# A change to a kernel

A Trainium2 kernel in raw Bass. Each change is traced through the code before it is run; then its result is given, and at the end why.

## The inputs

From the reference program:

~~~python
D_MODEL = 1024
BATCH = 1
SEQ = 512
DEPTH = 1
D_RNN = 1024
N_RNN_BLOCKS = 8
RNN_BLOCK = D_RNN // N_RNN_BLOCKS
CONV_WIDTH = 4
LRU_C = 8.0
HEAD_DIM = 64
N_Q_HEADS = 16
N_KV_HEADS = 4
Q_PER_KV = N_Q_HEADS // N_KV_HEADS
D_ATTN = N_Q_HEADS * HEAD_DIM
D_KV = N_KV_HEADS * HEAD_DIM
WINDOW = 128
BLOCK = 128
ROPE_DIM = HEAD_DIM // 4
ROPE_THETA = 500000.0
NORM_EPS = 1e-6
OFF_RNN_X = 0
OFF_RNN_G = OFF_RNN_X + D_RNN
OFF_Q = OFF_RNN_G + D_RNN
OFF_K = OFF_Q + D_ATTN
OFF_V = OFF_K + D_KV
OFF_ATTN_G = OFF_V + D_KV
OFF_MERGE_R = OFF_ATTN_G + D_ATTN
OFF_MERGE_A = OFF_MERGE_R + D_MODEL
D_IN = OFF_MERGE_A + D_MODEL
DEPTH_2 = 2
N_MIXERS = 2
N_HEADS = 16
GROUP = N_HEADS // N_KV_HEADS
IDX_HEADS = 8
IDX_DIM = 64
TOPK_MAX = 256
Q_BLOCK = 128
ROPE_THETA_2 = 10000.0
CONV_WIDTH_2 = 3
FFN_HIDDEN = int(math.ceil(8 * D_MODEL / 3 / 256) * 256)
N_A = (DEPTH_2 + 1) // 2
N_B = DEPTH_2 // 2
Q_COLS = N_HEADS * HEAD_DIM
K_COLS = N_KV_HEADS * HEAD_DIM
KI_COLS = IDX_DIM
def setup_inputs(seed=0):
    out = dict(first_inputs(seed))
    for name, value in second_inputs(seed + 1).items():
        if name != "x":
            out[name + "_2"] = value
    return out
def setup_inputs(seed=0):
    import zlib
    import numpy as np
    out = dict(_drawn_inputs(seed))
    spreads = {}
    factors = {'norm_g': 7.012,
     'conv_b': 3.225,
     'lru_b_a': 8.0,
     'lru_b_x': 8.0,
     'attn_sinks': 8.0,
     'norm1_g_2': 4.044,
     'norm2_g_2': 6.439,
     'attn_q_norm_g_2': 8.0,
     'attn_k_norm_g_2': 8.0,
     'idx_k_ln_g_2': 8.0,
     'idx_k_ln_b_2': 8.0}
    for name, (base, spread) in spreads.items():
        noise = np.random.default_rng([zlib.crc32(name.encode()), seed]).standard_normal(out[name].shape)
        drawn = base * np.exp(spread * noise) if base else spread * noise
        out[name] = __import__('jax').numpy.asarray(drawn.astype(out[name].dtype))
    for name, factor in factors.items():
        out[name] = (out[name] * factor).astype(out[name].dtype)
    return out
~~~

## The kernel

This version passes the check below. Parts that the changes do not touch are left out, as marked.

~~~python
from contextlib import ExitStack, contextmanager
import math
import numpy as np
import concourse.bass as bass
from concourse import mybir
F32 = mybir.dt.float32
F32R = mybir.dt.float32r
I32 = mybir.dt.int32
ACT = mybir.ActivationFunctionType
ALU = mybir.AluOpType
AXX = mybir.AxisListType.X
P = 128
S = 512
KC = 8
NB = S // P
# ... lines 16 to 18 left out
TILE = KC * P
HALF = TILE // 2
# ... lines 21 to 26 left out
NRL = 5
# ... lines 28 to 64 left out
def first_rope_tables():
    half = 8
    freq = (500000.0 ** (-np.arange(0, 2 * half, 2, dtype=np.float64) / (2 * half))).astype(np.float32)
    ang = (np.arange(S, dtype=np.float32)[:, None] * freq[None, :]).astype(np.float64)
    cos, sin = np.ones((P, S), np.float32), np.zeros((P, S), np.float32)
    for head in (0, HD):
        cos[head:head + 2 * half] = np.concatenate([np.cos(ang), np.cos(ang)], 1).T
        sin[head:head + 2 * half] = np.concatenate([-np.sin(ang), np.sin(ang)], 1).T
# ... lines 73 to 110 left out
T_WO = T_MA + 16
T_QKV2 = T_WO + 8
T_AO2 = T_QKV2 + 17
# ... lines 114 to 124 left out
class Tile:
    def __init__(self, t0, i=0):
        self.t0, self.i = t0, i
        self.n = i * 4 + t0
        self.slot = t0 % 4
        self.turn = i + t0 // 4
        self.bank = t0 % 2
        self.uses = i * 2 + t0 // 2
    def next(self):
        return Tile(self.t0 + 1, self.i)
class Tally:
    def __init__(self, sem):
        self.sem, self.n = sem, 0
    def up(self, instruction, by=1):
# ... lines 139 to 150 left out
def ds(at, n):
    return slice(at, at + n) if isinstance(at, int) else bass.ds(at, n)
# ... lines 153 to 156 left out
def build(nc, x, stream, ada, crow, lru_w, prm, cst, rope1, pos, out):
    with ExitStack() as ctx:
# ... lines 159 to 170 left out
        U = at("U", BIG, unit[3])
# ... lines 172 to 176 left out
        Q = at("Q", BIG, unit[5])
        YA_hi = at("YA_hi", BIG, unit[5], F32R)
        I = at("I", BIG, unit[6])
# ... lines 180 to 184 left out
        QI = at("QI", 4 * S, unit[3])
# ... lines 186 to 188 left out
        RL = at("RL", NRL * S, unit[6] + S * 8)
        WORK = at("WORK", S, unit[6] + S * 28)
        SCALL = at("SCALL", 3 * S, unit[7])
# ... lines 192 to 194 left out
        ZC = at("ZC", BIG, unit[3])
        B_hi = at("B_hi", BIG, unit[4], F32R)
        B_lo = at("B_lo", BIG, unit[5], F32R)
        RAW = at("RAW", 4 * TILE)
        W_hi = at("W_hi", 4 * HALF, dt=F32R)
        W_lo = at("W_lo", 4 * HALF, dt=F32R)
# ... lines 201 to 218 left out
        WI = at("WI", NB * 8, sb1 + S * 8)
        XC = at("XC", S, sb1 + S * 12)
        SQ = at("SQ", 2 * S, unit[7] + S * 24)
        QR = at("QR", 3 * S, unit[4])
# ... lines 223 to 238 left out
        SPR = at("SPR", 4 * P, sb1)
        YT = at("YT", 2 * P)
        LQ = G1
        assert cursor[0] <= nc.sbuf_usable_end, (cursor[0], nc.sbuf_usable_end)
        ps = [ctx.enter_context(nc.psum_tensor(f"bank{b}", [P, S], F32)) for b in range(8)]
        def sem(name):
            return ctx.enter_context(nc.semaphore(name))
        consts_in, prm_in, lru_in, pos_in = sem("consts_in"), sem("prm_in"), sem("lru_in"), sem("pos_in")
        x_in = [sem(f"x_in{k}") for k in range(4)]
        rope_in = sem("rope_in")
        raw_in = [sem(f"raw_in{k}") for k in range(4)]
        ada_in = [sem(f"ada_in{k}") for k in range(4)]
        out_done = sem("out_done")
        hi_done, lo_done, used = sem("hi_done"), sem("lo_done"), sem("used")
        bank_free = [sem("bank_free0"), sem("bank_free1")]
        ada_used, mod_cols = sem("ada_used"), sem("mod_cols")
        crow_in, crow_done = sem("crow_in"), sem("crow_done")
        dve_chain, pool_chain = sem("dve_chain"), sem("pool_chain")
        prm_done = sem("prm_done")
        x_new, sq_done, ss_step = sem("x_new"), sem("sq_done"), sem("ss_step")
        var_done, root_done, rinv_done = sem("var_done"), sem("root_done"), sem("rinv_done")
        stat_mm, t1_done, h_hi_done, h_lo_done = sem("stat_mm"), sem("t1_done"), sem("h_hi_done"), sem("h_lo_done")
        x_final = sem("x_final")
        ones_done = sem("ones_done")
        u_done, gate_mm, gate_out = sem("u_done"), sem("gate_mm"), sem("gate_out")
        b2_done, root_b = sem("b2_done"), sem("root_b")
        ta_done, iu_done, states_done = sem("ta_done"), sem("iu_done"), sem("states_done")
        qraw, rot_mm, rope_done, v_done = sem("qraw"), sem("rot_mm"), sem("rope_done"), sem("v_done")
        x1_zero, half_in = sem("x1_zero"), [sem(f"half_in{k}") for k in range(3)]
        head_in, head_sq = sem("head_in"), sem("head_sq")
        ki_raw, ki_centred, ki_copy, ki_sq = sem("ki_raw"), sem("ki_centred"), sem("ki_copy"), sem("ki_sq")
        ki_normed, ki_rot, ki_done = sem("ki_normed"), sem("ki_rot"), sem("ki_done")
        kcol_mm, krinv, krow_mm, krow_used, k_sum, kd_done = (sem(n) for n in (
# ... lines 272 to 278 stand in the diff
        fn_done, prod_done, a_hi_done, a_lo_done = sem("fn_done"), sem("prod_done"), sem("a_hi_done"), sem("a_lo_done")
        ga_done = sem("ga_done")
        qk_mm, ttr_done, negm_done = sem("qk_mm"), sem("ttr_done"), sem("negm_done")
        exp_done, norm_done = sem("exp_done"), sem("norm_done")
        pt_mm, pt_out, pv_mm, yt_out = sem("pt_mm"), sem("pt_out"), sem("pv_mm"), sem("yt_out")
        pt_dve = sem("pt_dve")
        recip_done, spread_mm, spread_out = sem("recip_done"), sem("spread_mm"), sem("spread_out")
        yy_done, y_hi_done, y_lo_done = sem("yy_done"), sem("y_hi_done"), sem("y_lo_done")
        def cs(name):
            a, n = CST[name]
            return CS[:, a:a + n]
        def pr(name, j=0, n=1):
            a, _ = PRM[name]
            return PR[:, ds(j + a, n)]
        def ch(t, j, n=S):
            return t[:, ds(j * S, n)]
        SPN = COL[:, 0:8]
        def gcol(layer, which, j):
            return COL[:, ds(j + (24 + 16 * layer + 8 * which), 1)]
        def mod(layer, m, j):
            return MOD[:, ds(j + (48 * layer + 8 * m), 1)]
        def q_scale(n, head):
            c = 64 + (head // 2) * 8 + 2 * n + head % 2
            return VQ[:, c:c + 1]
        def q_minus(n, g):
            return VQ[:, 128 + 16 * g:128 + 16 * g + 16].rearrange("p (c t k) -> p c t k", c=2, t=4)[:, :, n, :]
        STEPS = att_steps(1) + att_steps(2)
        PT_COUNT = [0]
        for _, _, ks in STEPS:
            PT_COUNT.append(PT_COUNT[-1] + len(ks))
        def PT_OUT(s):
            return PT_COUNT[s] if s <= 28 else PT_COUNT[28] + 2 * (s - 28)
        block = ctx.enter_context(nc.Block())
        @block.sync
        def _(sp):
            def raw(tile, waits=True):
                if waits:
                    sp.wait_ge(lo_done, (tile.n - 3) * 2)
                sp.dma_start(RAW[:, tile.slot * TILE:(tile.slot + 1) * TILE],
                             stream[ds(tile.n, 1), :, :].rearrange("a p c -> (a p) c")).then_inc(raw_in[tile.slot], 16)
            def ada_load(a_static, a, waits=True):
                if waits:
                    sp.wait_ge(ada_used, a - 3)
                slot = a_static % 4
                sp.dma_start(AW[:, slot * ADA_W:(slot + 1) * ADA_W],
                             ada[ds(a, 1), :, :].rearrange("a p c -> (a p) c")).then_inc(ada_in[slot], 16)
# ... lines 325 to 351 left out
            for t in range(0, T_FFN0):
                if t == T_QKV2 + 13:
# ... lines 354 to 381 left out
        def _(pe):
            def linear(tile, hi, lo, chunks=KC, first=None, between=None, own=True):
                dst = ps[tile.bank][:]
# ... lines 385 to 387 left out
                for half in range(2):
                    sl = (2 * tile.slot + half) % 4
                    pe.wait_ge(lo_done, tile.n * 2 + (half + 1))
                    ks = range(4 * half, min(4 * half + 4, chunks))
                    for k in ks:
                        if first is not None:
                            pe.wait_ge(*first(k))
                        c = sl * HALF + (k % 4) * P
                        wh, wl = W_hi[:, c:c + P], W_lo[:, c:c + P]
                        pe.matmul(dst, wh, ch(hi, k), start=(k == 0), stop=False)
                        pe.matmul(dst, wh, ch(lo, k), start=False, stop=False)
                        mm = pe.matmul(dst, wl, ch(hi, k), start=False, stop=(k == chunks - 1))
# ... lines 400 to 403 left out
            def values(tile, between=None):
# ... lines 405 to 407 left out
                hi2, lo2 = (t[:, :].rearrange("p (t c) -> p t c", t=2) for t in (W_hi, W_lo))
                for k in range(KC):
                    if k % 4 == 0:
                        pe.wait_ge(lo_done, nxt.n * 2 + (k // 4 + 1))
                    c = (k // 4) * HALF + (k % 4) * P
                    wh, wl = hi2[:, :, c:c + P], lo2[:, :, c:c + P]
                    for n in range(NB):
                        dst = ps[n // 2][:, (n % 2) * 256:(n % 2 + 1) * 256].rearrange("p (t c) -> p t c", t=2)
                        hh, hl = (t[:, k * S + n * P:k * S + (n + 1) * P] for t in (H_hi, H_lo))
                        pe.matmul(dst, hh, wh, start=(k == 0 and n % 2 == 0), stop=False, skip_group_check=True)
                        pe.matmul(dst, hh, wl, start=False, stop=False, skip_group_check=True)
                        mm = pe.matmul(dst, hl, wh, start=False, stop=(k == KC - 1), skip_group_check=True)
# ... lines 420 to 423 left out
            def linear_pair(t0, idx, bank=PAIR_BANK):
# ... lines 425 to 427 left out
                for k in range(KC):
                    if k % 4 == 0:
                        pe.wait_ge(lo_done, b.n * 2 + k // 4 + 1)
                    pe.wait_ge(h_hi_done, 8 * idx + k + 1)
                    at = [((2 * tile.slot + k // 4) % 4) * HALF + (k % 4) * P for tile in (a, b)]
                    for dst, c in zip((ps[bank], ps[b.bank]), at):
                        pe.matmul(dst[:], W_hi[:, c:c + P], ch(H_hi, k), start=(k == 0), stop=False)
                        pe.matmul(dst[:], W_lo[:, c:c + P], ch(H_hi, k), start=False, stop=False)
                    pe.wait_ge(h_lo_done, 8 * idx + k + 1)
                    mm = pe.matmul(ps[bank][:], W_hi[:, at[0]:at[0] + P], ch(H_lo, k), start=False, stop=(k == 7))
                    if k % 4 == 3:
                        mm.then_inc(used, 1)
                    mm = pe.matmul(ps[b.bank][:], W_hi[:, at[1]:at[1] + P], ch(H_lo, k), start=False, stop=(k == 7))
# ... lines 441 to 455 left out
            def busy(n, tile):
# ... lines 457 to 459 left out
                else:
                    pe.wait_ge(lo_done, tile.n * 2 + 1)
                    at = 2 * tile.slot % 4 * HALF
                    w, moving = W_hi[:, at:at + P], W_hi[:, at:at + S]
                for _ in range(n):
                    pe.matmul(ps[7][:], w, moving, start=True, stop=True)
            def busy_heads(n):
                pe.wait_ge(lo_done, T_AO2 * 2 + 1)
                at = 2 * (T_AO2 % 4) % 4 * HALF
                for _ in range(n):
                    pe.matmul(ps[4][:, 2 * P:4 * P], W_hi[:, at:at + P], W_hi[:, at:at + 2 * P], start=True, stop=True)
# ... lines 471 to 490 left out
            def qk(s, heads=range(4)):
                g, n, keys = STEPS[s]
                w = len(keys) * P
                for h in heads:
                    m = 4 * (s - 16) + h
                    half, chunk = h % 2, 2 * g + h // 2
                    if s < 16:
                        dst = ps[2 + half][:, (h // 2) * 256:(h // 2) * 256 + w]
                        if s and h == 0:
                            pe.wait_ge(ttr_done, 4 * s)
                    else:
                        dst = ps[QK_BANK(s, h)][:, 0:w]
                        if s > 16:
                            pe.wait_ge(ttr_done, 64 + m - 3)
                    rows = slice(64 * half, 64 * half + 64)
                    k0 = KD_AT(g, half) + keys[0] * P
                    mm = pe.matmul(dst, Q[rows, chunk * S + n * P:chunk * S + (n + 1) * P],
# ... lines 508 to 621 left out
            busy(5, Tile(T_QKV2))
            square_sums(2, (ch(SQ, 0), ch(SQ, 1)), True)
            busy(6, Tile(T_QKV2))
# ... lines 625 to 627 left out
            busy(3, Tile(T_QKV2))
# ... lines 629 to 646 left out
            def index(n, k):
# ... lines 648 to 655 left out
                for h in (2 * chunk, 2 * chunk + 1):
                    u = IDX_UNIT(n, h)
                    if u >= 2 and (n > 1 or chunk % 2 == 0):
                        pe.wait_ge(relu_done, u - 1)
                    rows, w = slice(64 * (h % 2), 64 * (h % 2) + 64), (n + 1) * P
# ... lines 661 to 712 left out
            def in_q(c):
                def body(k):
# ... lines 715 to 721 left out
                    if c == 7 and k == 5:
                        pe.wait_ge(kd_across, 64)
                        pe.wait_ge(krow_used, 3)
                        pe.wait_ge(relu_done, IDX_UNITS)
# ... lines 726 to 735 left out
            linear_pair(T_QKV2, 1)
            for c, body in enumerate((in_qi1, in_qi2, in_qi3, in_k0, in_k1)):
                linear(Tile(T_QKV2 + 2 + c), H_hi, H_lo, between=body, own=c > 0)
            index(1, 7)
            values(Tile(T_QKV2 + 7), between=in_values)
            head_rows(2)
            for c in range(8):
                if c == 5:
                    pe.wait_ge(x_new, 16)
                linear(Tile(T_QKV2 + 9 + c), H_hi, H_lo, between=in_q(c))
# ... lines 746 to 811 left out
        def _(act):
            def split_hi(tile, halves=range(2), fn=ACT.Copy):
                act.wait_ge(raw_in[tile.slot], tile.turn * 16 + 16)
                for half in halves:
                    sl = (2 * tile.slot + half) % 4
                    if not (isinstance(tile.n, int) and 2 * tile.n + half < 4):
                        act.wait_ge(used, tile.n * 2 + (half - 3))
                    c = tile.slot * TILE + half * HALF
                    act.activation(W_hi[:, sl * HALF:(sl + 1) * HALF], RAW[:, c:c + HALF], fn).then_inc(hi_done, 1)
# ... lines 821 to 840 left out
            def gate_fn(tile, fn, p, dst=None):
# ... lines 842 to 844 left out
                par = p % 2 if isinstance(p, int) else dst
                act.activation(ch(G1, par), ps[tile.bank][:], fn).then_inc(fn_done, 1)
            def product_hi(dst, p, par):
                act.wait_ge(prod_done, p + 1)
                act.copy(dst, ch(Y2, par)).then_inc(a_hi_done, 1)
# ... lines 850 to 870 left out
            def evac1(c):
# ... lines 872 to 877 left out
                act.sem_inc(bank_free[tile.bank], 1)
# ... lines 879 to 882 left out
            def tanh_exp(j):
                act.wait_ge(prm_done, 4)
                act.activation(ch(T, j), ch(R, j), ACT.Tanh, scale=SPN[:, j:j + 1]).then_inc(ta_done, 1)
                act.wait_ge(ta_done, 3 * j + 1)
                act.activation(ch(R, j), ch(R, j), ACT.Exp, scale=COL[:, 72 + j:73 + j]).then_inc(ta_done, 1)
# ... lines 888 to 905 left out
            def values_out(tile, v):
# ... lines 907 to 909 left out
                for b in range(2):
                    act.wait_ge(v_done, v + b + 1)
                    act.sem_inc(bank_free[b], 1)
# ... lines 913 to 917 left out
            def exps(s):
# ... lines 919 to 923 left out
                for h in range(4):
# ... lines 925 to 928 left out
                    else:
                        act.activation(SB[:, a:a + w], SB[:, a:a + w], ACT.Exp, bias=SM[:, m + 4 + h:m + 5 + h],
                                       scale=q_scale(n, 4 * g + h),
# ... lines 932 to 960 left out
            def ga_out(t, j):
# ... lines 962 to 966 left out
                act.sem_inc(bank_free[t % 2], 1)
# ... lines 968 to 973 left out
            def fn_free(t):
                fn_count[0] += 1
                act.wait_ge(fn_done, fn_count[0])
                act.sem_inc(bank_free[t % 2], 1)
# ... lines 978 to 1012 left out
            def pair_body(t0, i, fn, p0, dst_hi, b0, behind_norm=False):
                for q in range(2):
# ... lines 1015 to 1026 left out
                    act.sem_inc(bank_free[ga.bank], 1)
# ... lines 1028 to 1033 left out
            for k in range(KC):
# ... lines 1035 to 1041 left out
                act.activation(ch(SQ, 1), ch(X, k), ACT.Square, scale=pr("final_g", k)).then_inc(sq_done, 1)
# ... lines 1043 to 1050 left out
            norm_hi(1, lambda k: mod(0, 0, k), Tile(T_QKV2 + 2))
            def index_keys_out():
                tile = Tile(T_QKV2)
# ... lines 1054 to 1058 left out
                act.sem_inc(bank_free[tile.bank], 1)
            def index_keys_centred():
# ... lines 1061 to 1064 left out
                act.copy(WI[:, :], ps[5][:, 0:32]).then_inc(wi_done, 1)
            def head_out(c, i, gain=None):
                tile = Tile(T_QKV2 + c)
                ready(tile)
                if gain is not None:
                    q = i - 4
                    if q == 0:
                        act.wait_ge(kcol_mm, 1)
                    elif q >= 2:
                        if q < 4:
                            act.wait_ge(kcol_mm, q)
                        else:
                            act.wait_ge(qcol_mm, q - 3)
                    if i < 13:
                        act.activation(ch(SQ, q % 2), ps[tile.bank][:], ACT.Square).then_inc(head_sq, 1)
                if i >= 3:
                    act.wait_ge(rope_done, 10 + i - 2)
                if gain is None:
                    ins = act.copy(ch(QN, (i + 1) % 3), ps[tile.bank][:])
                else:
                    ins = act.mul(ch(QN, (i + 1) % 3), ps[tile.bank][:], pr(gain))
                ins.then_inc(head_in, 1)
                if i == 13:
                    act.activation(ch(SQ, q % 2), ps[tile.bank][:], ACT.Square).then_inc(head_sq, 1)
                act.wait_ge(head_in, i + 1)
                if gain is not None:
                    act.wait_ge(head_sq, i - 3)
                act.sem_inc(bank_free[tile.bank], 1)
            def relu(u):
                act.wait_ge(idx_mm, u + 1)
                if u >= NRL:
                    act.wait_ge(relu_used, u - NRL + 1)
# ... lines 1097 to 1102 stand in the diff
            split_hi(Tile(T_QKV2 + 3))
            index_keys_centred()
            for c in (2, 3, 4):
                if c > 2:
                    split_hi(Tile(T_QKV2 + c + 1))
                head_out(c, c - 1)
            split_hi(Tile(T_QKV2 + 6))
            head_out(5, 4, "k_g")
            split_hi(Tile(T_QKV2 + 7))
            relu(0)
            split_hi(Tile(T_QKV2 + 8), (0,))
            relu(1)
            head_out(6, 5, "k_g")
            relu(2)
            relu(3)
            split_hi(Tile(T_QKV2 + 8), (1,))
            for u in range(4, 9):
                relu(u)
            split_hi(Tile(T_QKV2 + 9), (0,))
            for u in range(9, 12):
                relu(u)
            values_out(Tile(T_QKV2 + 7), 2)
            split_hi(Tile(T_QKV2 + 9), (1,))
            for c in range(9, 17):
                split_hi(Tile(T_QKV2 + c + 1))
# ... lines 1128 to 1133 stand in the diff
                if s < 31 and s != 27:
                    exps(s + 1)
                if s == 27:
                    probs_out(s, (0, 1))
                spread_copy(s)
                probs_out(s, (2,) if s == 27 else None)
                if s > 17:
                    heads_hi(s - 2)
                if s == 27:
                    exps(s + 1)
            heads_hi(30)
            heads_hi(31)
            def residual_squares(t0, c0):
                for k in range(KC):
                    split_hi(Tile(t0 + k + 1))
                    if k == 7:
                        split_hi(Tile(t0 + 9))
                    act.wait_ge(x_new, c0 - 8 + k + 1)
                    square(k, c0 + k)
            residual_squares(T_AO2, 24)
            root(3, 1)
            norm_hi(2, lambda k: mod(0, 3, k), Tile(T_FFN0 + 2))
            def ffn(t_first, layer, pairs0, c0):
                pn = pairs0
                for kind, t0, bodies, _ in ffn_parts(t_first, layer):
                    if kind[0] == "gu":
                        if kind[1] == 0:
                            pair_body(t0, 0, ACT.Silu, pn, A_hi[0], pn, True)
                        with act.Fori(1 if kind[1] == 0 else 0, bodies) as i:
                            pair_body(t0, i, ACT.Silu, pn, A_hi[kind[1] % 2], pn)
                        pn += 2 * bodies
                    elif kind[1] < 2:
# ... lines 1166 to 1176 left out
            pair_body(T_CONV, 0, ACT.Copy, 24 + 22, None, 24 + 22, True)
            with act.Fori(1, 4) as i:
                pair_body(T_CONV, i, ACT.Copy, 24 + 22, None, 24 + 22)
# ... lines 1180 to 1192 left out
                        pair_body(t0, 0, ACT.Silu, pn, A_hi[0], fnn, True)
                    with act.Fori(1 if kind[1] == 0 else 0, bodies) as i:
                        pair_body(t0, i, ACT.Silu, pn, A_hi[kind[1] % 2], fnn)
                    pn += 2 * bodies
                    fnn += 2 * bodies
                elif kind[1] < 2:
                    with act.Fori(0, bodies) as i:
                        for q in range(4):
                            split_hi(Tile(t0 + q + 1, i))
                else:
                    for q in range(7):
                        split_hi(Tile(t0 + q + 1))
        @block.gpsimd
        def _(pool):
            pool.memset(YA_hi[:, 0:S].bitcast(F32), 1.0).then_inc(ones_done, 1)
            pool.memset(HALF_NEG[:, 0:1], -0.5).then_inc(pool_chain, 1)
            for x in QX1[:2]:
                pool.memset(x[:, :], 0.0).then_inc(pool_chain, 1)
            pool.memset(QX1[2][:, :], 0.0).then_inc(x1_zero, 1)
            pool.wait_ge(pool_chain, 3)
            for j in range(KC):
                pool.wait_ge(gate_out, 2 * KC)
                pool.wait_ge(u_done, j + 1)
                pool.tensor_tensor(ch(I, j), ch(I, j), ch(U, j), ALU.mult).then_inc(iu_done, 1)
            def power(i):
                pool.wait_ge(head_var, i + 1)
                if i < 3:
                    v, r = VK[:, 24 * i:24 * i + 8], VK[:, 24 * i + 8:24 * i + 16]
                else:
                    c, n = Q_PARTS[i - 3]
                    v, r = VQ[:, 64 + c:64 + c + n], VQ[:, c:c + n]
                pool.tensor_tensor(r, v, HALF_NEG[:, 0:1].to_broadcast([P, r.shape[1]]), ALU.pow).then_inc(head_pow, 1)
# ... lines 1225 to 1237 stand in the diff
                    pool.wait_ge(relu_used, u + 1)
                    pool.tensor_tensor(dst[:, w - P:w], dst[:, w - P:w], cs("mask_diag"), ALU.add).then_inc(sum_step, 1)
            def times_cosine(i):
# ... lines 1241 to 1251 stand in the diff
                    times_cosine(i)
                if i < 10:
                    index_sum(2 * (i - 6))
                    times_cosine(i)
                    index_sum(2 * (i - 6) + 1)
            power(5)
            def y_region(t, s):
                g, n, _ = STEPS[s]
                return t[:, :].rearrange("p (k t) -> p k t", t=S)[:, 2 * g:2 * g + 2, n * P:(n + 1) * P]
            for s in range(16, 31):
                pool.wait_ge(y_hi_done, s + 1)
                heads = YT2[:, (s % 2) * 2 * P:(s % 2 + 1) * 2 * P].rearrange("p (k t) -> p k t", k=2)
                pool.tensor_tensor(y_region(YA2_lo, s), heads, y_region(YA_hi, s), ALU.subtract).then_inc(y_lo_done, 1)
        @block.vector
        def _(dve):
            chain = Tally(dve_chain)
            def link(ins):
                chain.up(ins)
                dve.wait_ge(dve_chain, chain.n)
            def split_lo(tile, halves=range(2)):
                for half in halves:
                    sl = (2 * tile.slot + half) % 4
                    dve.wait_ge(hi_done, tile.n * 2 + (half + 1))
                    c = tile.slot * TILE + half * HALF
                    w = slice(sl * HALF, (sl + 1) * HALF)
                    dve.tensor_tensor(W_lo[:, w], RAW[:, c:c + HALF], W_hi[:, w], ALU.subtract).then_inc(lo_done, 1)
            def ready(tile):
                dve.wait_ge(used, tile.n * 2 + 2)
            def ada_step(q, r):
                a = r * 4 + q
                dve.wait_ge(ada_in[q], r * 16 + 16)
                if isinstance(r, int) and a == 0:
# ... lines 1284 to 1287 left out
                dve.tensor_tensor_reduce(out=w, in0=w, in1=CROW[:], scale=1.0, scalar=0.0, op0=ALU.mult,
# ... lines 1289 to 1303 left out
            def variance(z, w):
                dve.wait_ge(stat_mm, STAT_COLS(z))
                dve.sem_inc(ss_step, 1)
# ... lines 1307 to 1320 left out
            def norm_lo(idx, gain, shift=None, third=None):
                def lo(k):
                    dve.wait_ge(h_hi_done, 8 * idx + k + 1)
                    if shift is None:
                        ins = dve.tensor_tensor(ch(H_lo, k), ch(G1, k % 2), ch(H_hi, k), ALU.subtract)
                    else:
                        ins = dve.scalar_tensor_tensor(out=ch(H_lo, k), in0=ch(G1, k % 2), scalar=shift(k),
                                                       in1=ch(H_hi, k), op0=ALU.add, op1=ALU.subtract)
# ... lines 1329 to 1366 left out
            for i, t in enumerate(U_ORDER):
# ... lines 1368 to 1375 left out
                for d in (1, 2, 3):
                    dst = U[:, t * S + d:(t + 1) * S]
                    ins = dve.scalar_tensor_tensor(out=dst, in0=src[:, 0:S - d], scalar=pr("conv_w", 8 * (3 - d) + t),
                                                   in1=dst, op0=ALU.mult, op1=ALU.add)
# ... lines 1380 to 1383 left out
                dve.sem_inc(bank_free[tile.bank], 1)
                ada_at(t)
            def lru_b(j):
# ... lines 1387 to 1389 left out
                dve.sem_inc(b2_done, 1)
# ... lines 1391 to 1395 left out
            def rope1_out(c):
# ... lines 1397 to 1406 left out
                dve.sem_inc(rope_done, 1)
            def add_keys(kc, a, b):
                for half in range(2):
                    rows = slice(64 * half, 64 * half + 64)
                    for other in range(2):
                        to = slice(64 * other, 64 * other + 64)
                        link(dve.tensor_tensor(KD[to, KD_AT(2 * kc + half, other):KD_AT(2 * kc + half, other) + S],
# ... lines 1414 to 1435 left out
            def scores(s):
# ... lines 1437 to 1442 left out
                for h in range(4):
# ... lines 1444 to 1446 left out
                    dve.tensor_tensor_reduce(out=SB1[:, a:a + w], in0=src, in1=mask, scale=SCALE,
# ... lines 1448 to 1450 left out
                dve.tensor_tensor(SM[:, m + 12:m + 16], pr("sinks", 4 * g, 4), SM[:, m:m + 4],
                                  ALU.subtract).then_inc(dve_chain, 1)
# ... lines 1453 to 1456 left out
                dve.sem_inc(negm_done, 1)
# ... lines 1458 to 1493 left out
            def y_out(s):
                heads = YT[:, :].rearrange("p (k t) -> p k t", k=2)
                dve.wait_ge(y_hi_done, s + 1)
                dve.tensor_tensor(y_region(YA_lo, s), heads, y_region(YA_hi, s),
                                  ALU.subtract).then_inc(y_lo_done, 1)
            GA_NEED = [2, 4, 6, 8]
            p, fnc = [0], [0]
            def fill_out(t, kind, j):
# ... lines 1502 to 1509 left out
                elif kind == "R":
# ... lines 1511 to 1517 left out
                    dve.sem_inc(bank_free[tile.bank], 1)
            def fill_lo(kind, j):
                if kind == "gr":
                    dve.wait_ge(a_hi_done, y_n[0] + 1)
                    dve.tensor_tensor(ch(YR_lo, j), ch(Y2, j % 2), ch(YR_hi, j), ALU.subtract).then_inc(a_lo_done, 1)
# ... lines 1523 to 1568 left out
            def cosine_argument():
# ... lines 1570 to 1572 left out
                dve.sem_inc(xc_done, 1)
            def ma_body(i):
                for q in range(4):
# ... lines 1576 to 1583 left out
                    if q % 2:
# ... lines 1585 to 1590 left out
                        dve.sem_inc(bank_free[tile.bank], 1)
                        dve.tensor_tensor(ch(Y2, par), ch(Y2, par), ch(MG, jj), ALU.add).then_inc(prod_done, 1)
                        dve.wait_ge(a_hi_done, i * 2 + (8 + q // 2 + 1))
                        dve.tensor_tensor(ch(MG_lo, jj), ch(Y2, par), ch(MG_hi, jj), ALU.subtract).then_inc(a_lo_done, 1)
# ... lines 1595 to 1597 left out
            for k in range(KC):
# ... lines 1599 to 1606 left out
                dve.sem_inc(bank_free[tile.bank], 1)
# ... lines 1608 to 1634 left out
            dve.sem_inc(ss_step, 2)
# ... lines 1636 to 1646 left out
            norm_lo(1, lambda k: COL[:, 56 + k:57 + k], lambda k: mod(0, 0, k), Tile(T_QKV2 + 2))
# ... lines 1648 to 1656 left out
            def key_roots(i):
                dve.wait_ge(head_pow, i + 1)
                root_step(VK[:, 24 * i:24 * i + 8], VK[:, 24 * i + 8:24 * i + 16], VK[:, 24 * i + 16:24 * i + 24])
                dve.sem_inc(krinv, 1)
# ... lines 1661 to 1672 left out
            def turned(i, src, rotated, dst):
# ... lines 1674 to 1677 left out
                if src is None:
                    dve.wait_ge(q_cos, i - 5)
                    a = ch(QR, i % 2)
                if dst is not None:
                    link(dve.tensor_tensor(dst, a, b, ALU.add))
            def rope2_out(i):
                dve.wait_ge(rot_mm, i + 1)
                dst = ch(QI, i) if i < 4 else (ch(QR, i - 4) if i < 6 else ch(Q, i - 6))
                turned(i, ch(QN, (i + 1) % 3) if i < 6 else None, ps[1 if i == 13 else 3][:], dst)
                dve.sem_inc(rope_done, 1)
            def index_keys_normed():
# ... lines 1689 to 1692 left out
                dve.sem_inc(krow_used, 1)
                dve.tensor_scalar(ch(QR, 1), XC[:, :], pr("ki_b"), None, ALU.add).then_inc(ki_normed, 1)
            def index_keys_turned():
                dve.wait_ge(ki_rot, 1)
                dve.wait_ge(ki_normed, 1)
                turned(0, ch(QR, 1), ps[7][:], None)
                for half in range(2):
                    link(dve.tensor_tensor(KI[64 * half:64 * half + 64, :], RAB[0:64, 0:S], RAB[0:64, S:2 * S], ALU.add))
                dve.sem_inc(ki_done, 1)
            def keys_normed(kc):
                dve.wait_ge(krow_mm, kc + 2)
                link(dve.tensor_tensor(ch(KD, kc), ch(QR, kc), ps[2][:], ALU.mult))
                dve.sem_inc(krow_used, 1)
                dve.sem_inc(kd_done, 1)
            def index_sum(u):
                n, heads = (1, IDX_PAIRS[u]) if u < 4 else (2, (u - 4,))
                w = (n + 1) * P
                dst = SCALL[:, (n - 1) * S:(n - 1) * S + w]
                dve.wait_ge(relu_done, u + 1)
                for x, h in enumerate(heads):
                    rl = RL[:, (u % NRL) * S + x * w:(u % NRL) * S + (x + 1) * w]
                    wcol = WI[:, n * 8 + h:n * 8 + h + 1]
                    if h == 0:
                        link(dve.tensor_scalar(dst, rl, wcol, None, ALU.mult))
                    else:
                        link(dve.scalar_tensor_tensor(out=dst, in0=rl, scalar=wcol, in1=dst,
                                                      op0=ALU.mult, op1=ALU.add))
                dve.sem_inc(relu_used, 1)
                if h == 7:
                    link(dve.tensor_tensor(dst[:, w - P:w], dst[:, w - P:w], cs("mask_diag"), ALU.add))
            M8 = SM[:, 48:56]
            rounds_done = [0]
            def select(rounds):
                for r in range(rounds_done[0], rounds_done[0] + rounds):
                    n, q = 1 + r // (TOPK // 8), r % (TOPK // 8)
# ... lines 1728 to 1734 stand in the diff
                        b = BIAS[:, n * S:n * S + w]
                        link(dve.tensor_tensor(b, work, score, ALU.is_equal))
                        link(dve.tensor_scalar(b, b, NEG, None, ALU.mult))
                rounds_done[0] += rounds
            def scale_x(c):
                dve.scalar_tensor_tensor(out=ch(X, c), in0=ch(X, c), scalar=pr("final_g", c), in1=ps[6][:],
                                         op0=ALU.mult, op1=ALU.mult).then_inc(x_new, 1)
            split_lo(Tile(T_QKV2 + 2), (1,))
            scale_x(0)
            scale_x(1)
            link(dve.tensor_copy(BIAS[:, 0:P], cs("mask_diag")))
            split_lo(Tile(T_QKV2 + 3))
            scale_x(2)
            rope2_out(0)
            key_variance(0)
            split_lo(Tile(T_QKV2 + 4))
            scale_x(3)
            key_roots(0)
            rope2_out(1)
            split_lo(Tile(T_QKV2 + 5))
            index_keys_normed()
            scale_x(4)
            index_keys_turned()
            rope2_out(2)
            split_lo(Tile(T_QKV2 + 6))
            scale_x(5)
            rope2_out(3)
            split_lo(Tile(T_QKV2 + 7))
            scale_x(6)
            index_sum(0)
            key_variance(1)
            split_lo(Tile(T_QKV2 + 8), (0,))
            rope2_out(4)
            key_roots(1)
            index_sum(1)
            index_sum(2)
            index_sum(3)
            split_lo(Tile(T_QKV2 + 8), (1,))
            scale_x(7)
            index_sum(4)
            key_variance(2)
            keys_normed(0)
            key_roots(2)
            index_sum(5)
            rope2_out(5)
            index_sum(6)
            index_sum(7)
            select(2)
            index_sum(8)
            split_lo(Tile(T_QKV2 + 9), (0,))
            index_sum(9)
            index_sum(10)
            index_sum(11)
            select(1)
            split_lo(Tile(T_QKV2 + 9), (1,))
            select(1)
            keys_normed(1)
# ... lines 1792 to 1798 stand in the diff
                    query_variance(1)
                rope2_out(6 + c - 10)
                if c == 16:
                    query_roots(0)
                else:
                    select(ROUNDS_Q[c - 10])
            def score(s, h):
                g, n, keys = STEPS[s]
                w = len(keys) * P
                m = (s % 2) * 24
                if h == 0 and s > 17:
                    dve.wait_ge(pt_mm, PT_COUNT[s - 1])
                dve.wait_ge(qk_mm, 4 * s + h + 1)
                a = (s % 2) * 4 * S + h * w
                dve.tensor_tensor_reduce(out=SB2[:, a:a + w], in0=ps[QK_BANK(s, h)][:, 0:w], in1=BIAS[:, n * S:n * S + w],
                                         scale=1.0, scalar=-3e38, op0=ALU.add, op1=ALU.max,
                                         accum_out=SM[:, m + h:m + h + 1]).then_inc(ttr_done, 1)
            def minus_max(s):
                g, n, keys = STEPS[s]
                m = (s % 2) * 24
                dve.wait_ge(ttr_done, 4 * s + 4)
                dve.tensor_tensor(SM[:, m + 4:m + 8].rearrange("p (c k) -> p c k", c=2),
                                  SM[:, m:m + 4].rearrange("p (c k) -> p c k", c=2), q_minus(n, g),
                                  ALU.mult).then_inc(negm_done, 1)
            def first_probs_out(s):
                for c in (0, 1):
                    dve.wait_ge(pt_mm, PT_COUNT[s] + c + 1)
                    dve.wait_ge(pv_mm, s)
                    dve.tensor_copy(ch(PT2, c), ps[PT_BANKS[1][c]][:]).then_inc(pt_dve, 1)
            for h in range(4):
                score(16, h)
            minus_max(16)
            for h in range(2):
# ... lines 1832 to 1838 left out
            for s in range(16, 32):
# ... lines 1840 to 1843 left out
                if s - 16 < len(ROUNDS_S):
                    select(ROUNDS_S[s - 16])
# ... lines 1846 to 1858 left out
            dve.tensor_tensor(y_region(YA2_lo, 31), YT2[:, 2 * P:4 * P].rearrange("p (k t) -> p k t", k=2),
                              y_region(YA_hi, 31), ALU.subtract).then_inc(y_lo_done, 1)
            def residual(t0, c0, layer, m, x0):
                for k in range(KC):
# ... lines 1863 to 1870 left out
                    dve.sem_inc(bank_free[tile.bank], 1)
# ... lines 1872 to 1878 left out
            def swiglu_body(t0, i, p0, f0, y0, g, with_ada, r, behind_norm=False):
                for q in range(4):
# ... lines 1881 to 1885 left out
                    if q % 2:
# ... lines 1887 to 1896 left out
                        dve.sem_inc(bank_free[tile.bank], 1)
                        dve.tensor_tensor(ch(A_lo[g % 2], jj), ch(Y2, par), ch(A_hi[g % 2], jj),
                                          ALU.subtract).then_inc(a_lo_done, 1)
                    if with_ada:
                        ada_step(q, i + r)
            def ffn(t_first, layer, p0, f0, y0, c0):
                r = ADA_COLS // 4
                for kind, t0, bodies, with_ada in ffn_parts(t_first, layer):
# ... lines 1905 to 1912 left out
                    elif kind[1] < 2:
                        with looped(dve, bodies, chain, 4) as i:
                            for q in range(4):
# ... lines 1916 to 1922 left out
                                dve.sem_inc(bank_free[tile.bank], 1)
# ... lines 1924 to 1927 left out
                    else:
                        for k in range(KC):
# ... lines 1930 to 1935 left out
                            if k < 6:
                                dve.wait_ge(x_final, k + 1)
                                dve.sem_inc(bank_free[tile.bank], 1)
# ... lines 1939 to 1944 left out
            def conv_body(i, behind_norm=False):
                for q in range(4):
# ... lines 1947 to 1951 left out
                    if q % 2:
# ... lines 1953 to 1958 left out
                        dve.sem_inc(bank_free[tile.bank], 1)
# ... lines 1960 to 1963 left out
                        for d in (1, 2):
                            dst = ZC[:, ds(j * S + d, S - d)]
                            ins = dve.scalar_tensor_tensor(out=dst, in0=Y2[:, par * S:par * S + S - d],
                                                           scalar=pr("conv3_w", j + 8 * (2 - d)),
                                                           in1=dst, op0=ALU.mult, op1=ALU.add)
# ... lines 1969 to 1972 left out
            conv_body(0, True)
            with looped(dve, 3, chain, 2 * 3) as i:
                conv_body(i + 1)
            with dve.Fori(0, 2) as i:
                for q in range(4):
                    tile = Tile(T_CONVB + q, i)
                    split_lo(tile.next())
                    ready(tile)
                    par = q % 2
                    j = i * 4 + q
                    dve.wait_ge(a_lo_done, i * 4 + (16 + 22 + q))
                    dve.tensor_tensor(ch(Y2, par), ps[tile.bank][:], ch(ZC, j), ALU.mult).then_inc(prod_done, 1)
                    dve.wait_ge(a_hi_done, i * 4 + (16 + 22 + q + 1))
                    dve.sem_inc(bank_free[tile.bank], 1)
                    dve.tensor_tensor(ch(B_lo, j), ch(Y2, par), ch(B_hi, j), ALU.subtract).then_inc(a_lo_done, 1)
            residual(T_CO, 40, 1, 2, 0)
            inv_rms(5)
            norm_lo(4, lambda k: gcol(1, 1, k), lambda k: mod(1, 3, k), Tile(T_FFN1 + 2))
            ffn(T_FFN1, 1, 62, 54, 46, 0)
TWO_PI_PARTS = []
_rest = 2 * math.pi
for _bits in (6, 12):
    _unit = 2.0 ** -_bits if not TWO_PI_PARTS else 2.0 ** -17
    _part = math.floor(_rest / _unit) * _unit
    TWO_PI_PARTS.append(_part)
    _rest -= _part
TWO_PI_PARTS.append(_rest)
QK_BANKS = (2, 7, 5, 3)
PT_BANKS = ((4, 5), (0, 1, 4, 0))
PAIR_BANK = 3
U_ORDER = (1, 0, 2, 3, 4, 5, 6, 7)
Q_PARTS = ((0, 32), (32, 24), (56, 8))
# ... lines 2005 to 2012 stand in the diff
    return QK_BANKS[h]
def IDX_UNIT(n, h):
    return 2 * (h // 4) + h % 2 if n == 1 else 8 * n - 12 + h
def STAT_COLS(z):
    return 2 * z + 1
def STAT_ROWS(z):
    return 2 * z + 2
def ffn_parts(t0, layer):
    out = []
    for kind, tiles in ((("gu", 0), 16), (("gu", 1), 16), (("down", 0), 8), (("gu", 2), 12), (("down", 1), 8),
                        (("down", 2), 8)):
        out.append((kind, t0, tiles // 4, layer == 0 and kind in (("gu", 0), ("gu", 1), ("down", 0), ("down", 1))))
        t0 += tiles
    return out
def column_tiles(w):
    rows, cols = w.shape
    return w.reshape(rows // P, P, cols // P, P).transpose(2, 1, 0, 3).reshape(cols // P, P, rows)
def columns(v):
    return v.reshape(-1, P).T
def kernel(**inputs):
    import concourse.bacc as bacc
    from concourse.bass_utils import run_bass_kernel_spmd
    a = {k: np.asarray(v) for k, v in inputs.items()}
    tiles = {"w_in": column_tiles(a["w_in"][0]), "w_rnn_out": column_tiles(a["w_rnn_out"][0]),
             "w_attn_out": column_tiles(a["w_attn_out"][0]), "w_o": column_tiles(a["w_o"][0])}
    w2 = a["attn_w_in_2"][0]
    w2 = np.concatenate([w2, np.zeros((w2.shape[0], 17 * P - w2.shape[1]), w2.dtype)], 1)
    tiles["attn_in"] = column_tiles(w2)
    tiles["attn_out"] = column_tiles(a["attn_w_out_2"][0])
    tiles["conv_in"] = column_tiles(a["conv_w_in_2"][0])
    tiles["conv_out"] = column_tiles(a["conv_w_out_2"][0])
    for layer in range(2):
# ... lines 2045 to 2091 left out
~~~

## The check

Each version is built for the chip and then run in the instruction-level simulator with its race detector on. The run must end, and the outputs must be finite and agree with the reference within bounds. A version can fail by a data race, a semaphore race, a deadlock, NaN or inf, wrong values, a read of memory that it has not written, or a refusal by the build. The simulator fills memory that was never written with NaN and refuses most reads of bytes that still belong to an earlier tile.

## Change 1, to the kernel above

~~~diff
--- before.py
+++ after.py
@@ -272,7 +272,7 @@
             "kcol_mm", "krinv", "krow_mm", "krow_used", "k_sum", "kd_done"))
         qcol_mm, kd_across = sem("qcol_mm"), sem("kd_across")
         head_var, head_pow = sem("head_var"), sem("head_pow")
-        q_cos, sum_step = sem("q_cos"), sem("sum_step")
+        q_cos, sum_step, weight_done = sem("q_cos"), sem("sum_step"), sem("weight_done")
         wi_mm, wi_done = sem("wi_mm"), sem("wi_done")
         xc_done, xsq_done = sem("xc_done"), sem("xsq_done")
         idx_mm, relu_done, relu_used = sem("idx_mm"), sem("relu_done"), sem("relu_used")
@@ -1097,6 +1097,12 @@
                 w = S if u < 4 else (3 * P if u < 12 else S)
                 act.activation(RL[:, (u % NRL) * S:(u % NRL) * S + w], ps[(5, 7)[u % 2]][:, 0:w],
                                ACT.Relu).then_inc(relu_done, 1)
+            def weighted(h):
+                u = 12 + h
+                act.wait_ge(relu_done, u + 1)
+                rl = RL[:, (u % NRL) * S:(u % NRL) * S + S]
+                act.activation(SCALL[:, 2 * S:3 * S] if h == 0 else rl, rl, ACT.Copy,
+                               scale=WI[:, 24 + h:25 + h]).then_inc(weight_done, 1)
             split_hi(Tile(T_QKV2 + 2), (1,))
             index_keys_out()
             head_out(1, 0)
@@ -1128,6 +1134,8 @@
                 if c < 13:
                     relu(12 + 2 * (c - 9))
                     relu(13 + 2 * (c - 9))
+                    weighted(2 * (c - 9))
+                    weighted(2 * (c - 9) + 1)
                 head_out(c, c - 3, "q_g")
             exps(16)
             for s in range(16, 32):
@@ -1225,13 +1233,11 @@
             def index_sum(h):
                 u, w = 12 + h, S
                 dst = SCALL[:, 2 * S:3 * S]
-                pool.wait_ge(relu_done, u + 1)
-                rl, wcol = RL[:, (u % NRL) * S:(u % NRL) * S + w], WI[:, 24 + h:25 + h]
+                rl = RL[:, (u % NRL) * S:(u % NRL) * S + w]
+                pool.wait_ge(weight_done, h + 1)
                 if h == 0:
-                    pool.tensor_scalar(dst, rl, wcol, None, ALU.mult).then_inc(relu_used, 1)
+                    pool.sem_inc(relu_used, 1)
                 else:
-                    pool.tensor_scalar(rl, rl, wcol, None, ALU.mult).then_inc(sum_step, 1)
-                    pool.wait_ge(sum_step, h)
                     pool.wait_ge(relu_used, u)
                     pool.tensor_tensor(dst, dst, rl, ALU.add).then_inc(relu_used, 1)
                 if h == 7:
@@ -1241,11 +1247,21 @@
                 pool.wait_ge(head_in, i + 1)
                 pool.wait_ge(rope_done, 10 + i - 1)
                 pool.tensor_tensor(ch(QR, i % 2), ch(QN, (i + 1) % 3), ROPE[:, 0:S], ALU.mult).then_inc(q_cos, 1)
+            def low_weights(tile):
+                pool.wait_ge(lo_done, tile.n * 2)
+                for half in range(2):
+                    sl = (2 * tile.slot + half) % 4
+                    pool.wait_ge(hi_done, tile.n * 2 + (half + 1))
+                    c = tile.slot * TILE + half * HALF
+                    w = slice(sl * HALF, (sl + 1) * HALF)
+                    pool.tensor_tensor(W_lo[:, w], RAW[:, c:c + HALF], W_hi[:, w], ALU.subtract).then_inc(lo_done, 1)
             power(0)
             power(1)
             power(2)
             pool.wait_ge(kd_done, 2)
             for i in range(6, 14):
+                if i in LOW_ON_POOL:
+                    low_weights(Tile(T_QKV2 + i + 4))
                 if i in (11, 13):
                     power(3 if i == 11 else 4)
                 if i >= 10:
@@ -1728,7 +1744,7 @@
                     w = (n + 1) * P
                     score, work = SCALL[:, (n - 1) * S:(n - 1) * S + w], WORK[:, 0:w]
                     if q == 0 and n == 3:
-                        dve.wait_ge(sum_step, 8)
+                        dve.wait_ge(sum_step, 1)
                     link(dve.max(M8, score if q == 0 else work))
                     link(dve.match_replace(work, M8, score if q == 0 else work, TAKEN))
                     if q == TOPK // 8 - 1:
@@ -1792,7 +1808,9 @@
             split_lo(Tile(T_QKV2 + 10))
             select(3)
             for c in range(10, 17):
-                split_lo(Tile(T_QKV2 + c + 1))
+                if c - 3 not in LOW_ON_POOL:
+                    dve.wait_ge(lo_done, (T_QKV2 + c + 1) * 2)
+                    split_lo(Tile(T_QKV2 + c + 1))
                 if c == 14:
                     query_variance(0)
                 if c == 16:
@@ -2005,8 +2023,9 @@
 V_ORDER = ((0, 1, 2, 3), (2, 3, 0, 1))
 IDX_UNITS = 20
 IDX_PAIRS = ((0, 2), (1, 3), (4, 6), (5, 7))
-ROUNDS_Q = [4, 5, 4, 4, 4, 3]
-ROUNDS_S = [1, 1, 1, 1, 1, 2, 2, 2, 2, 2, 2]
+LOW_ON_POOL = (7, 8, 9, 10, 12)
+ROUNDS_Q = [5, 5, 5, 4, 4, 3]
+ROUNDS_S = [1, 1, 1, 1, 1, 1, 1, 2, 2, 2, 2]
 def KD_AT(head, half):
     return (head // 2 + (0 if head % 2 == half else 2)) * S
 def QK_BANK(s, h):
~~~

### Trace

1. The hunks in order.
- Hunk 1 adds the semaphore `weight_done`.
- Hunk 2 adds ScalarE `weighted(h)`: it reads an `RL` slot and `WI[:, 24+h]`, and writes `SCALL[:, 2S:3S]` (h = 0) or `RL` in place.
- Hunk 3 calls `weighted` twice per trip, c = 9..12.
- Hunk 4 removes Pool's two `tensor_scalar` forms, the `relu_done` wait, the wait `sum_step >= h` and seven `sum_step` increments. Pool now waits on `weight_done`.
- Hunk 5 adds Pool `low_weights` (reads `RAW`, `W_hi`; writes `W_lo`; counts `lo_done`), called for i in `LOW_ON_POOL`.
- Hunk 6 lowers VectorE's `sum_step` wait from 8 to 1.
- Hunk 7 skips `split_lo` for Pool's tiles and adds a `lo_done` wait.
- Hunk 8 adds `LOW_ON_POOL` and alters `ROUNDS_Q` and `ROUNDS_S`.

2. Is each tile split exactly once? With T = `T_QKV2`, Pool takes i = 7, 8, 9, 10, 12, so tiles T+11, 12, 13, 14, 16. VectorE skips c = 10, 11, 12, 13, 15, the same tiles, and keeps T+15 (c = 14) and T+17 (c = 16). Each tile adds 2 to `lo_done`, so totals are unchanged.

3. Can two engines increment `lo_done` at once? Pool waits `lo_done >= 2n` before tile n, and VectorE waits `(T_QKV2 + c + 1) * 2` before T+15 and T+17. Every handover is therefore gated on all earlier halves. The two halves of a tile come from one engine and cover all 128 partitions, each Q7 core running its share in order, so 2n+1 names half 0. The `W_lo` slot is protected by `hi_done`, since `split_hi` waits `used >= 2n + half - 3` first.

4. `weighted`: `relu_done >= u+1` covers the read of `RL`. For h = 1, u = 13, slot 3, the write is in place. The next relu to that slot, u = 18, waits `relu_used >= 14`, given by Pool's add for h = 1, which waits `weight_done >= 2`. For h = 0 the bare `sem_inc` (value 13) follows `weight_done >= 1`. Through `weight_done` it is ordered after VectorE's twelve increments only as far as the `relu` waits reach, so it needs its own check.

5. `relu(12)` waits `relu_used >= 8` and `relu(13)` waits 9. Pool however has passed `kd_done >= 2`, which `keys_normed(1)` raises after `index_sum(11)` on VectorE. All twelve increments precede Pool's thirteenth, and for h = 1 `relu_used >= 13` still orders the add after the h = 0 write.

6. The write to `SCALL[:, 2S:3S]` moves from Pool, which had passed `kd_done >= 2`, to ScalarE, which has not. Does another name still hold these bytes? `SCALL` starts at `unit[7]` and spans 3·512·4 = 6144 bytes, so the block is bytes 4096..6144. `SQ` starts at `unit[7] + S*24` = 12288, disjoint. Other tenants of `unit[7]` are in lines left out. VectorE already wrote bytes 0..3584 of it in `index_sum(0..7)`, which `relu(12)` follows by `relu_used >= 8`. No printed access conflicts.

7. `WI` is written by ScalarE (`wi_done`) and now read by ScalarE as a pointer scale. No `wi_done` wait is printed in `weighted`, nor in VectorE's `index_sum`, whose read is ordered by `relu_done`, raised later on ScalarE, whose queue the Trainium skill (PSUM — Partial Sum Buffer) calls strict FIFO. `weighted` waits on the same `relu_done`, so it has the same cover.

8. `sum_step`: previously 7 + 1 = 8, now only the mask add increments it, so 1 matches. That add waits `relu_used >= 20`, the last Pool add.

9. Round totals: old `ROUNDS_Q` 24 plus `ROUNDS_S` 17 = 41; new 26 plus 15 = 41. Before the loop 2+1+1+3 = 7 rounds run, total 48 = 3 × 16, so n = 3 starts at r = 32. New cumulative counts after c = 10..15: 12, 17, 22, 26, 30, 33. Round 32 now runs in trip c = 15 and waits `sum_step >= 1`, given at Pool's i = 9 after `index_sum(7)`. That needs nothing from VectorE past `rope2_out(7)` (`times_cosine(9)` waits `rope_done >= 18`, i.e. i = 7 if `rope2_out(i)` yields 11 + i), so it is met. `BIAS` block 3 finishes at r = 47, in the last `ROUNDS_S` entry (s = 26) both before and after.

10. Is there a cycle through Pool's order? `low_weights(T+11)` at i = 7 needs `hi_done` of T+11, issued by ScalarE at c = 10 after `head_out(9)`, which needs the linear of T+9 and `lo_done` from VectorE. `split_hi(T+11)` needs `used` up to 2(T+10), the end of linear T+9. Pool's i = 6 needs `head_in >= 7`, also c = 9. Clear.
At i = 9, T+13: `split_hi` at c = 12 follows `head_out(11)` and needs linear T+11, whose low halves came at i = 7. ScalarE's relus 16, 17 need `relu_used` 12, 13; relus 18, 19 need 14, 15, from Pool's i = 6 and i = 7. PE's `index` waits only on `relu_done` for these units. Clear.

11. Later trips. i = 10 (T+14): needs `head_out(12, 9)`, waiting `rope_done >= 17` (`rope2_out(6)`, needing `q_cos >= 1`). Met. VectorE c = 14 waits for T+14's halves and `hi_done` T+15, issued after `head_out(13, 10)`, needing `rope2_out(7)`. Met. `power(3)` at i = 11 needs `query_variance(0)` at c = 14, after that split. i = 12 (T+16): needs T+15 low, and `head_out(14, 11)`, needing `rope2_out(8)`. Met. VectorE c = 16 waits for T+16 low; Pool reaches i = 12 after `times_cosine(11)`, needing `rope_done >= 20` (`rope2_out(9)`, c = 13). `power(4)` at i = 13 follows `query_variance(1)`. No cycle appears.

12. Legality. ScalarE `Copy` with a `[P,1]` SBUF scale: the Trainium skill (ScalarE: Activation LUTs) allows per-partition pointer scales; `act.mul(..., pr(gain))` is the same form. Pool's new subtract touches only SBUF, so the PSUM ban is respected. It writes `W_lo`, declared `F32R`, which feeds matmuls. The passing code memsets `YA_hi` on Pool through `.bitcast(F32)`, but Pool also subtracts into `YA2_lo` with `YA_hi` (F32R) as input, the same instruction and role; the declaration of `YA2_lo` is left out. The Trainium skill does not say whether GpSimd may write float32r.

13. The reuse of `RAW`: `sp.wait_ge(lo_done, (tile.n - 3) * 2)` means tile n−4 is fully subtracted, which step 3's total order preserves, whichever engine read it.

14. No fault follows from the printed lines. The riskiest new accesses are ScalarE's early write of `SCALL[:, 2S:3S]`, ordered by `relu_used >= 8` and read after `pool.wait_ge(weight_done, h + 1)`, and the two-engine `lo_done`, closed by `pool.wait_ge(lo_done, tile.n * 2)` and the new VectorE wait. The forecast is a pass, with a race or a build refusal as the residual risks.

Verdict before the run: it passes the check (chance of passing: 66 in 100).

### Result

The version passed the check. It also gave the right result on a Trainium2 chip.

## Why change 1 passed

A near version failed with a semaphore race:

~~~text
SemaphoreRace: DVE (I-13911) increments semaphore 119:lo_done from 182 to 183 and is not ordered after PE (I-4087)'s wait for it >= 181, which can be met by Pool (I-11996) (incremented it to 181) and also by this update: on hardware the wait may pass after either.
~~~

From that version to this one:

~~~diff
--- before.py
+++ after.py
@@ -1810,4 +1810,5 @@
             for c in range(10, 17):
                 if c - 3 not in LOW_ON_POOL:
+                    dve.wait_ge(lo_done, (T_QKV2 + c + 1) * 2)
                     split_lo(Tile(T_QKV2 + c + 1))
                 if c == 14:
~~~

The change lets two engines increment `lo_done`: Pool's `low_weights` takes tiles `T_QKV2` + 11, 12, 13, 14 and 16, and VectorE's `split_lo` keeps +15 and +17. PE waits `lo_done >= tile.n * 2 + (half + 1)` and reads that count as "this half of `W_lo` is written". The rule, from the message: a wait on a shared counter whose increments are all equal, as here, is sound only when each increment that it does not count is ordered after the wait or after the increments that it counts. With one writer, VectorE's queue gave that order. `hi_done` does not give it, because `split_lo` waits only for ScalarE.

`pool.wait_ge(lo_done, tile.n * 2)` and `dve.wait_ge(lo_done, (T_QKV2 + c + 1) * 2)` make each writer wait for all earlier halves.

The near version lacks the VectorE wait. PE's wait for 181 = 2·90 + 1 is half 0 of tile 90, met by Pool (I-11996). VectorE (I-13911), raising 182 to 183, is half 0 of tile 91, so the handover is at c = 14 or c = 16, the only two where a VectorE tile follows a Pool tile. With no wait for 182, VectorE's increment could arrive first and release PE before Pool had written that half of `W_lo`; that harm on a chip is not run. With the wait, VectorE starts at 182, after both of Pool's increments.

The trace in hindsight. Step 3 decided it: it named both `lo_done` waits as gating each handover, and the VectorE one is the line the near version lacked. One detail of step 6 is false: `index_sum(0..7)` writes bytes 0..1024 (n = 1, w = 256) and 2048..3584 (n = 2, w = 384) of `SCALL`, not all of 0..3584; the step's conclusion stands. Step 10's claim that PE's `index` waits only on `relu_done` is not shown, since part of `index` is left out; the run ended without a deadlock. Step 6 rested on left-out tenants of `unit[7]`, step 9 on an inferred `rope_done` offset, step 12 on the unprinted `YA2_lo` declaration. The result settles these: the race detector flagged no access to `SCALL`, the build accepted Pool's write to the `F32R` tensor `W_lo`, and the chip run gave the right result.

To carry over. When work that increments a counting semaphore is split between two engines, check at each handover, in both directions, for every wait that does not count the increments of the engine taking over, that these increments are ordered after that wait or after the increments that it counts, for instance by a wait for the full count of the earlier increments.
